# A change to a kernel

A Trainium2 kernel in Tile. Each change is traced through the code before it is run; then its result is given, and at the end why.

## The inputs

From the reference program:

~~~python
D_MODEL = 1024
BATCH = 1
SEQ = 512
DEPTH = 1
DEC_BATCH = 1
DEC_SEQ = 2048
PAST_LEN = 128
HEAD_DIM = 64
DIFF_HEADS = D_MODEL // (4 * HEAD_DIM)
DIFF_VDIM = 2 * HEAD_DIM
DIFF_WIDTH = DIFF_HEADS * DIFF_VDIM
SWA_HEADS = D_MODEL // (2 * HEAD_DIM)
SWA_KV_HEADS = SWA_HEADS // 4
SWA_GROUP = SWA_HEADS // SWA_KV_HEADS
SWA_WIDTH = SWA_HEADS * HEAD_DIM
MIX_WIDTH = DIFF_WIDTH + SWA_WIDTH
WINDOW = 128
BLOCK = 128
QBLOCK = 128
N_EXPERTS = 16
EXPERT_FF = 1024
CAPACITY_FACTOR = 2
ROPE_THETA = 10000.0
EPS = 1e-6
W_DQ = DIFF_HEADS * 2 * HEAD_DIM
W_DK = DIFF_HEADS * 2 * HEAD_DIM
W_DV = DIFF_WIDTH
W_SQ = SWA_HEADS * HEAD_DIM
W_SK = SWA_KV_HEADS * HEAD_DIM
W_SV = SWA_KV_HEADS * HEAD_DIM
IN_WIDTH = W_DQ + W_DK + W_DV + W_SQ + W_SK + W_SV
kernel_name = "hymba_diff_band_gqa_expert_choice_encoder"
_drawn_inputs = setup_inputs
def setup_inputs(seed: int = 0) -> dict:
    key = jax.random.key(seed)
    ks = jax.random.split(key, 24)
    f32 = jnp.float32
    nrm = lambda k, shape, s: jax.random.normal(k, shape, f32) * s
    gain = lambda k, shape: 1.0 + 0.05 * jax.random.normal(k, shape, f32)
    return {
        "x_prompt": nrm(ks[0], (BATCH, SEQ, D_MODEL), 1.0),
        "x_sample": nrm(ks[1], (DEC_BATCH, DEC_SEQ, D_MODEL), 1.0),
        "attn_norm": gain(ks[2], (DEPTH, D_MODEL)),
        "w_in": nrm(ks[3], (DEPTH, D_MODEL, IN_WIDTH), D_MODEL ** -0.5),
        "diff_q_norm": gain(ks[4], (DEPTH, HEAD_DIM)),
        "diff_k_norm": gain(ks[5], (DEPTH, HEAD_DIM)),
        "lambda_q1": nrm(ks[6], (DEPTH, HEAD_DIM), 0.1),
        "lambda_k1": nrm(ks[7], (DEPTH, HEAD_DIM), 0.1),
        "lambda_q2": nrm(ks[8], (DEPTH, HEAD_DIM), 0.1),
        "lambda_k2": nrm(ks[9], (DEPTH, HEAD_DIM), 0.1),
        "diff_subln": gain(ks[10], (DEPTH, DIFF_VDIM)),
        "swa_q_norm": gain(ks[11], (DEPTH, HEAD_DIM)),
        "swa_k_norm": gain(ks[12], (DEPTH, HEAD_DIM)),
        "swa_sink": nrm(ks[13], (DEPTH, SWA_HEADS), 0.5),
        "w_out": nrm(ks[14], (DEPTH, MIX_WIDTH, D_MODEL), MIX_WIDTH ** -0.5),
        "ffn_norm": gain(ks[15], (DEPTH, D_MODEL)),
        "w_router": nrm(ks[16], (DEPTH, D_MODEL, N_EXPERTS), D_MODEL ** -0.5),
        "w_gate": nrm(ks[17], (DEPTH, N_EXPERTS, D_MODEL, EXPERT_FF), D_MODEL ** -0.5),
        "w_up": nrm(ks[18], (DEPTH, N_EXPERTS, D_MODEL, EXPERT_FF), D_MODEL ** -0.5),
        "w_down": nrm(ks[19], (DEPTH, N_EXPERTS, EXPERT_FF, D_MODEL), EXPERT_FF ** -0.5),
    }
def setup_inputs(seed=0):
    import zlib
    import numpy as np
    out = dict(_drawn_inputs(seed))
    spreads = {}
    factors = {'lambda_q1': 87.24,
     'lambda_k2': 100.924,
     'swa_q_norm': 6.672,
     'swa_k_norm': 8.0,
     'swa_sink': 8.0,
     'lambda_k1': 3.313}
    for name, (base, spread) in spreads.items():
        noise = np.random.default_rng([zlib.crc32(name.encode()), seed]).standard_normal(out[name].shape)
        drawn = base * np.exp(spread * noise) if base else spread * noise
        out[name] = __import__('jax').numpy.asarray(drawn.astype(out[name].dtype))
    for name, factor in factors.items():
        out[name] = (out[name] * factor).astype(out[name].dtype)
    return out
~~~

## The kernel

This version passes the check below. Parts that the changes do not touch are left out, as marked.

~~~python
import math
from contextlib import ExitStack
import concourse.bass as bass
import concourse.tile as tile
from concourse import mybir
from concourse.masks import make_identity
F32 = mybir.dt.float32
F32R = mybir.dt.float32r
BF = mybir.dt.bfloat16
I32 = mybir.dt.int32
AF = mybir.ActivationFunctionType
OP = mybir.AluOpType
AX = mybir.AxisListType.X
PSUM = bass.MemoryType.PSUM
DRAM = bass.MemoryType.DRAM
P = 128
D = 1024
KD = D // P
HD = 64
NS, NP = 16, 4
# ... lines 21 to 23 left out
E = 16
CS, CP = 256, 64
# ... lines 26 to 62 left out
        after = [[] for _ in range(n)]
# ... lines 64 to 92 left out
def hybrid_encoder_kernel(tc, a, out_s, out_p):
    nc = tc.nc
    ctx = ExitStack()
    def pool(stack, name, bufs=1, space=None, side=None):
# ... lines 97 to 102 left out
    with ctx:
# ... lines 104 to 117 left out
        ident = cst.tile([P, P], F32, name="ident")
        ones = cst.tile([P, P], BF, name="ones")
# ... lines 120 to 126 left out
        pid_i = cst.tile([P, NS], I32, name="pid_i")
# ... lines 128 to 146 left out
        with ExitStack() as st:
# ... lines 148 to 157 left out
            ps = pool(st, "psA", 2, PSUM)
# ... lines 159 to 207 left out
            def rope_1(z, G, tab, b, sq_first=True, eng=nc.gpsimd):
# ... lines 209 to 218 left out
                nc.vector.tensor_tensor(t2[:, :n].rearrange("p (g t d) -> p g t d", t=2, d=32),
                                        z.rearrange("p (g t d) -> p g t d", t=2, d=32)[:, :, ::-1, :],
                                        gs[:, pb, :].rearrange("p (t d) -> p t d", t=2)[:, None].to_broadcast([P, G, 2, 32]),
                                        op=OP.mult)
                eng.tensor_tensor(t1[:, :n], t1[:, :n], t2[:, :n], op=OP.add)
# ... lines 224 to 226 left out
            def rope_2(r):
# ... lines 228 to 230 left out
                nc.vector.tensor_reduce(ss[:, :G], sq[:, :n].rearrange("p (g d) -> p g d", d=HD), axis=AX, op=OP.add)
                nc.vector.tensor_scalar(ss[:, :G], ss[:, :G], 1.0 / HD, epsx_all[:, b:b + 1], op0=OP.mult, op1=OP.add)
# ... lines 233 to 237 left out
            def rope_b(r, eng=nc.vector):
                t1, f, G = r
                v = t1[:, :G * HD].rearrange("p (g d) -> p g d", d=HD)
                eng.tensor_tensor(v, v, f[:, :G, None].to_broadcast([P, G, HD]), op=OP.mult)
            def split_pairs(pk, q, n):
                for h in range(n):
                    nc.tensor.transpose(pk[:, h, :], q[:, h * P:(h + 1) * P], ident)
                hl = wk.tile([P, HEADS, 2, P], F32R, name="hl")
                nc.scalar.activation(hl[:, :n, 0, :], pk[:, :n], AF.Copy)
# ... lines 247 to 253 left out
            def zt(tag="z"):
                return ps.tile([P, 512], F32, name=tag, tag=tag)
            def mm_k(z, xhl, w, k, n=512):
                mm3(z, xhl[0][:, k, :], xhl[1][:, k, :], w[0][k][:, :n], w[1][k][:, :n], k == 0, k == KD - 1)
            def proj(z, xhl, w, n=512, at=None):
                for k in range(KD):
                    mm_k(z, xhl, w, k, n)
                    if at is not None:
                        at(k)
# ... lines 263 to 272 left out
            make_identity(nc, ident)
            jp_i = one.tile([P, P], I32, name="jp_i")
            nc.gpsimd.iota(jp_i, pattern=[[1, P]], base=0, channel_multiplier=-1)
            io_i = one.tile([P, CS], I32, name="io_i", tag="misc")
            nc.gpsimd.iota(io_i, pattern=[[1, CS]], base=0, channel_multiplier=0)
            nc.gpsimd.iota(pid_i, pattern=[[0, NS]], base=0, channel_multiplier=1)
            nc.gpsimd.iota(bid_i, pattern=[[1, NS]], base=0, channel_multiplier=0)
            Z, R, X = {}, {}, {}
# ... lines 281 to 353 left out
            def consts_1():
                nc.vector.tensor_scalar(tri, jp_i, 0.0, None, op0=OP.is_gt)
                nc.vector.memset(ones, 1.0)
                nc.vector.tensor_copy(iota_s, io_i)
                nc.vector.tensor_copy(iota_p[:, :CP], io_i[:, :CP])
                nc.vector.tensor_copy(iota_p[:, CP:], io_i[:, :CP])
# ... lines 360 to 365 left out
            def consts_2(lam):
                nc.vector.tensor_scalar(nsink, nsink, -1.0, None, op0=OP.mult)
                nc.vector.tensor_scalar(subln8, subln8, 1.0 - LAM_INIT, None, op0=OP.mult)
                lam_e = one.tile([P, 2], F32, name="lam_e")
                for i in range(2):
                    nc.vector.tensor_mul(lam[:, 2 * i], lam[:, 2 * i], lam[:, 2 * i + 1])
                    nc.vector.tensor_reduce(lam_e[:, i:i + 1], lam[:, 2 * i], axis=AX, op=OP.add)
                nc.scalar.activation(lam_e, lam_e, AF.Exp)
                nc.vector.scalar_tensor_tensor(neglam, lam_e[:, 1:2], -LAM_INIT, lam_e[:, 0:1],
                                               op0=OP.add, op1=OP.subtract)
# ... lines 376 to 431 left out
            def values(b, z):
                v = wk.tile([P, 512], F32, name="vv", tag="vv")
                nc.scalar.activation(v, z, AF.Copy, scale=rstd_all[:, b:b + 1])
# ... lines 435 to 447 left out
            nc.vector.tensor_scalar(mask3[:, 0:P], jp_i, 0.0, NEG, op0=OP.is_lt, op1=OP.mult)
            nc.vector.tensor_scalar(mask3[:, 2 * P:], jp_i, 0.0, NEG, op0=OP.is_gt, op1=OP.mult)
            def store_k(b):
                t1, f, G = RK[b]
                kd = smp.tile([P, 2, 2, HD], F32, name="kd", bufs=2)
                nc.vector.tensor_tensor(kd, t1.rearrange("p (g d) -> p g d", d=HD)[:, :, None].to_broadcast([P, 2, 2, HD]),
                                        f[:, :G, None, None].to_broadcast([P, 2, 2, HD]), op=OP.mult)
                RK[b] = kd
            def store_k2(b):
                pk = ps1.tile([P, HEADS, P], F32, name="pk", tag="pk")
                for g in range(2):
                    nc.tensor.transpose(pk[:, g, :], RK[b][:, g].rearrange("p r d -> p (r d)"), ident)
                sl = b % RING
                tok = slice(sl * P, (sl + 1) * P)
                nc.scalar.activation(skT[:, :, 0, tok], pk[:, :2], AF.Copy)
# ... lines 463 to 469 left out
            def store_qi(b, i):
                half = [slice(r * HD, (r + 1) * HD) for r in range(2)]
                if i == 0:
                    pk = PS[b] = ps1.tile([P, HEADS, P], F32, name="pk", tag="pk")
                    for p in range(HEADS):
                        nc.tensor.transpose(pk[:, p, :], RQ[b][0][:, p * P:(p + 1) * P], ident)
                elif i == 1:
                    SQ[b] = sq2 if b % 2 else smp.tile([P, HEADS, 2, P], F32R, name="sqs", bufs=1)
                    for r in range(2):
                        nc.scalar.activation(SQ[b][half[r], :, r], PS[b][half[r]], AF.Copy)
                else:
                    qs, pk = SQ[b], PS.pop(b)
# ... lines 482 to 488 left out
            def band_s(b, h):
# ... lines 490 to 493 left out
                s = PS[b, h] = ps.tile([P, 3 * P], F32, name="bs")
                nc.tensor.matmul(s[:, :w], SQ[b][:, h, :], skT[:, g, 0, keys], start=True, stop=False)
                nc.tensor.matmul(s[:, :w], SQ[b][:, h, :], skT[:, g, 1, keys], start=False, stop=True)
            def band_m(b, h):
# ... lines 498 to 502 left out
                s = PS.pop((b, h))
                sm = SM[b, h] = smp.tile([P, 3 * P], F32, name="sm", bufs=7)
                nc.vector.tensor_tensor_reduce(sm[:, :w], s[:, :w], mask3[:, m0:m0 + w], scale=1.0,
                                               scalar=NEG, op0=OP.add, op1=OP.max, accum_out=M8[b][:, 4, h:h + 1])
            def band_p(b, c):
                m8 = M8[b]
                hs = slice(2 * c, 2 * c + 2)
                nc.vector.scalar_tensor_tensor(m8[:, 0, hs], m8[:, 4, hs], -SCALE, nsink[:, hs], op0=OP.mult, op1=OP.min)
                nc.vector.tensor_sub(m8[:, 1, hs], m8[:, 0, hs], nsink[:, hs])
            def band_e(b, h):
                w = window(b)[1] * P
                m8 = M8[b]
                sm = SM[b, h]
                nc.scalar.activation(sm[:, :w], sm[:, :w], AF.Exp, bias=m8[:, 0, h:h + 1], scale=SCALE,
                                     accum_out=m8[:, 2, h:h + 1])
# ... lines 518 to 524 left out
            def band_d(b, h):
                w = window(b)[1] * P
                sm = SM[b, h]
                nc.gpsimd.tensor_scalar(sm[:, :w], sm[:, :w], M8[b][:, 3, h:h + 1], 1.0, op0=OP.mult, op1=OP.mult)
            def band_t(b, h):
                nk = window(b)[1]
                p = PS[b, h] = ps.tile([P, 3, P], F32, name="bt")
                sm = SM.pop((b, h))
                for j in range(nk):
                    nc.tensor.transpose(p[:, j, :], sm[:, j * P:(j + 1) * P], ident)
            def band_h(b, h):
                nk = window(b)[1]
                c, i = divmod(h, 2)
                if i == 0:
                    PT[b, c] = ptp.tile([P, 2, 3, 2, P], F32R, name="pt")
                nc.scalar.activation(PT[b, c][:, 0, :nk, i], PS[b, h][:, :nk], AF.Copy)
            def band_l(b, h):
                nk = window(b)[1]
                c, i = divmod(h, 2)
                pt = PT[b, c]
                nc.vector.tensor_sub(pt[:, 1, :nk, i], PS.pop((b, h))[:, :nk], pt[:, 0, :nk, i].bitcast(F32))
            def band_v(b, c):
                lo_b, nk = window(b)
                g = c // 2
                pt = PT.pop((b, c))
# ... lines 550 to 552 left out
                for j in range(nk):
                    for s in range(2):
                        nc.tensor.matmul(PO[b, g][:, c % 2], SV[lo_b + j][:, g], pt[:, s, j],
                                         start=(n == 0), stop=(n == 2 * nk - 1))
                        n += 1
            def band_o(b, g, i):
                po = PO[b, g].rearrange("p c i t -> p (c i) t")
                if i == 0:
                    o = BO[b, g] = wk.tile([P, 4, P], F32, name="bo", tag="vv" if b < NB - 1 else "t2")
                    nc.scalar.activation(o[:HD], po[HD:], AF.Copy)
# ... lines 563 to 568 left out
            def kv_post(b, z):
# ... lines 570 to 572 left out
                nc.scalar.activation(v[:, :, 0], zv, AF.Copy, scale=rstd_all[:, b:b + 1])
                return r1, v, zv
            def kv_post2(b, r1, v, zv):
                nc.vector.scalar_tensor_tensor(v[:, :, 1], zv, rstd_all[:, b:b + 1], v[:, :, 0].bitcast(F32),
                                               op0=OP.mult, op1=OP.subtract)
# ... lines 578 to 581 left out
            def next_x(b, i):
# ... lines 583 to 586 left out
                nc.scalar.activation(xh[:, k], xr[b][:, k], AF.Copy)
# ... lines 588 to 590 left out
            def at(dt, f, *args):
                events.append((clock[0] + dt, len(events), f, args))
            def tick(dt):
                clock[0] += dt
                while True:
                    due = [e for e in events if e[2] is not None and e[0] <= clock[0]]
# ... lines 597 to 601 left out
            def part_k(b):
# ... lines 603 to 605 left out
                at(3, kv_post2, b, *kv)
                at(14, store_k, b)
                at(22, store_k2, b)
            def part_q(b):
# ... lines 610 to 612 left out
                at(10, rope_q, b, r1)
                at(14, lambda: rope_b(RQ[b], nc.gpsimd))
                at(34, store_q, b)
# ... lines 616 to 619 left out
            def band_ops(b, h):
                c, g, odd = h // 2, h // 4, h % 2
                s, m, t, pt, po, o = (b, h, "s"), (b, h, "m"), (b, h, "t"), (b, c, "pt"), (b, g, "po"), (b, g, "o")
                pm = [(b, i, "m") for i in (h - 1, h)]
                m8 = (b, "m8", c)
                ops = [(1, "pe", 0.32, [("q", b)], [s], ("bs", 2, s), band_s, h),
                       (1, "dve", 0.47, [s], [m], [("sm", 7, m)] + ([("m8", 2, (b, "m8"))] if h == 0 else []), band_m, h)]
# ... lines 627 to 633 left out
                ops += [(30, "pe", 0.33, [m], [t], ("bt", 2, t), band_t, h),
                        (30, "act", 0.45, [t], [pt], None if odd else ("pt", 2, pt), band_h, h),
                        (30, "dve", 0.47, [t], [pt], None, band_l, h)]
                if odd:
                    ops.append((38, "pe", 0.66, [pt], [po], ("po", 1, po) if c % 2 == 0 else None, band_v, c))
# ... lines 639 to 642 left out
            def band(b):
                for h in range(8):
                    for dt, _, _, _, _, _, f, *args in band_ops(b, h):
                        at(5 * h + dt, f, b, *args)
            def drain():
                left = {(f, args) for _, _, f, args in events if f is not None}
# ... lines 649 to 665 left out
            for b in range(1, NB):
                if b + 2 < NB:
                    xr[b + 2] = load_xr(b + 2)
                if b + 1 < NB:
                    for i in range(4):
                        at(4 + 8 * i, next_x, b + 1, i)
# ... lines 672 to 682 left out
        with ExitStack() as st:
# ... lines 684 to 707 left out
            def load_prompt(h):
                t = pp.tile([P, 6, NP * P], F32R, name="ph")
# ... lines 710 to 714 left out
                v = pp.tile([P, NP, P], F32, name="pv")
# ... lines 716 to 718 left out
            class Unit:
                small = False
                def __init__(u, n, h, i):
                    u.n, u.h, u.i, u.nb = n, h, i, NP if u.small else NS
# ... lines 723 to 737 left out
                def m(u, j):
# ... lines 739 to 741 left out
                    nc.vector.tensor_reduce(m[:, j % 2:j % 2 + 1], u.S[j], axis=AX, op=OP.max)
                    if j % 2:
                        nc.vector.tensor_scalar(m[:, 2:], m[:, 0:1], m[:, 1:2], -SCALE, op0=OP.max, op1=OP.mult)
                def exp(u, j):
                    c, half = divmod(j, 2)
                    if j == 0:
                        u.pr = {}
                        u.sm = wk.tile([P, 2, 2], F32, name="csum")
                    if half == 0:
                        u.pr[c] = pp.tile([P, NS * P], F32, name=f"p{c}", bufs=3 - c)
                    nc.scalar.activation(u.pr[c][:, half * 1024:(half + 1) * 1024], u.S.pop(j), AF.Exp,
                                         bias=u.mx[:, c, 2:], scale=SCALE, accum_out=u.sm[:, c, half:half + 1])
                def sums(u):
                    u.r = wk.tile([P, 2], F32, name="cr")
                    nc.vector.tensor_add(u.r, u.sm[:, :, 0], u.sm[:, :, 1])
                    u.ratio()
                def ratio(u):
                    u.rs = wk.tile([P, 2], F32, name="crs")
                    nc.vector.reciprocal(u.rs, u.r)
                    nc.vector.scalar_tensor_tensor(u.r[:, 1:2], u.r[:, 0:1], neglam, u.rs[:, 1:2], op0=OP.mult, op1=OP.mult)
                def combine_v(u):
                    p0, p1 = (u.pr[c][:, :VW] for c in range(2))
                    nc.vector.scalar_tensor_tensor(p0, p1, u.r[:, 1:2], p0, op0=OP.mult, op1=OP.add)
                def combine_p(u, i):
                    p0, p1 = (u.pr[c] if u.small else u.pr[c][:, VW:] for c in range(2))
                    if i == 0:
                        nc.gpsimd.tensor_scalar(p1, p1, u.r[:, 1:2], 1.0, op0=OP.mult, op1=OP.mult)
                    else:
                        nc.gpsimd.tensor_tensor(p0, p0, p1, op=OP.add)
                def t(u, g):
                    u.pt = ps1.tile([P, 4, P], F32, name="cpt")
                    for j in range(4):
                        kb = 4 * g + j
                        nc.tensor.transpose(u.pt[:, j, :], u.pr[0][:, kb * P:(kb + 1) * P], ident)
                def tc(u, g):
                    if g == 0:
                        u.aT = pp.tile([P, u.nb, P], F32, name="aT", bufs=2)
                    nc.scalar.activation(u.aT[:, 4 * g:4 * g + 4, :], u.pt, AF.Copy)
                def pv(u, g):
                    if g == 0:
                        u.po = ps1.tile([P, 512], F32, name="cpo")[:, :P]
                    for j in range(4):
                        kb = 4 * g + j
                        nc.tensor.matmul(u.po, u.aT[:, kb, :], u.values(kb), start=(kb == 0), stop=(kb == u.nb - 1))
                def fin(u, i):
                    if i == 0:
                        u.o = wk.tile([P, P], F32, name="co")
                        nc.vector.tensor_scalar(u.o, u.po, u.rs[:, 0:1], None, op0=OP.mult)
                    elif i == 1:
                        u.ss = wk.tile([P, 3], F32, name="css")
                        nc.scalar.activation(wk.tile([P, P], F32, name="csq", bufs=2), u.o, AF.Square,
                                             accum_out=u.ss[:, 0:1])
                    elif i == 2:
                        nc.vector.tensor_scalar(u.ss[:, 1:2], u.ss[:, 0:1], 1.0 / P, EPS, op0=OP.mult, op1=OP.add)
                    elif i == 3:
                        pow_mhalf(u.ss[:, 2:3], u.ss[:, 1:2], 1)
                    else:
                        nc.vector.scalar_tensor_tensor(u.o, u.o, u.ss[:, 2:3], subln8, op0=OP.mult, op1=OP.mult)
# ... lines 800 to 802 left out
                def plan(u, pl):
# ... lines 804 to 813 left out
                    op("r", "dve", 0.5, u.sums, r=p, w=[r[0]])
# ... lines 815 to 818 left out
                def plan_out(u, op, v, p):
                    t, a, o, f = (u, "t"), (u, "a"), (u, "o"), (u, "f")
                    for g in range(u.nb // 4):
# ... lines 822 to 826 left out
                    late = u.h == HEADS - 1 and u.i >= u.nb - 4
                    op("f", "pool" if late else "sp", 1.1 if late else 0.1, u.store, late, r=[f], w=[("st", u.n)])
            class Prompt(Unit):
# ... lines 830 to 834 left out
                def m(u):
                    u.mx = wk.tile([P, 2], F32, name="pmx")
                    nc.vector.tensor_reduce(u.mx, u.S, axis=AX, op=OP.max)
                    nc.vector.tensor_scalar(u.mx, u.mx, -SCALE, None, op0=OP.mult)
# ... lines 839 to 842 left out
                def exp(u):
                    u.pr = [pp.tile([P, NP * P], F32, name=f"p{c}") for c in range(2)]
                    u.r = wk.tile([P, 2], F32, name="cr")
                    for c in range(2):
                        nc.scalar.activation(u.pr[c], u.S[:, c], AF.Exp, bias=u.mx[:, c:c + 1], scale=SCALE,
                                             accum_out=u.r[:, c:c + 1])
                def start(u):
                    u.q()
                    u.m()
                    at(2, u.exp)
                    at(3, u.ratio)
                    for i in range(2):
                        at(3, u.combine_p, i)
                    at(11, u.t, 0)
                    at(11, u.tc, 0)
                    at(12, u.pv, 0)
                    for i, dt in enumerate((12, 12, 14, 14, 16)):
                        at(dt, u.fin, i)
                    at(16, u.store, False)
# ... lines 862 to 867 left out
            def split_wo_h(c, h, k):
                if h == k == 0:
                    new_wo(c)
                nc.scalar.activation(wo[c][:, 0, 4 * h + k], wo_raw[c, h][:, k * 512:(k + 1) * 512], AF.Copy)
# ... lines 872 to 890 left out
            def first_t():
                MT[0] = mt_tiles()
                first["t"] = ps1.tile([P, 4, P], F32, name="cpt")
                for k in range(4):
                    nc.tensor.transpose(first["t"][:, k, :], MX[0][0][:, k * P:(k + 1) * P], ident)
            def first_split(i):
                src = first["t"] if i < 2 else MX[0][1]
                hi, lo = (t[:, i // 2 * 4:i // 2 * 4 + 4] for t in MT[0])
                if i % 2 == 0:
                    nc.scalar.activation(hi, src, AF.Copy)
# ... lines 901 to 908 left out
            H, N2, NT_, MT, MX, RT, first = ({} for _ in range(7))
# ... lines 910 to 919 left out
            plan_queries(*stream.pop(0))
            plan_keys(0)
            plan_values(0)
            plan_queries(*stream.pop(0))
            plan_keys(1)
            late = NS * (HEADS - 1)
            for h in range(HEADS):
                for i in range(NS):
# ... lines 928 to 933 left out
                    if i % 4 == 3 and stream:
                        plan_queries(*stream.pop(0))
# ... lines 936 to 940 left out
                for h in range(2):
                    raw = ("wr", c, h)
                    pl.op(-1, "load", 3, load_wo, c, h, w=[raw], ring=("wr", 2, raw))
                    for k in range(0 if c else 4):
                        hi, n = ("wh", h, k), late + 4 + 4 * h + k
                        pl.op(n, "act", 0.6, split_wo_h, c, h, k, r=[raw, ("wh", 0, 0)], w=[hi], ring=None if h + k else ("kd0", 1, hi))
                        pl.op(n, "pool", 1.25, split_wo_l, c, h, k, nc.gpsimd, r=[raw, hi], w=[("wl", h, k)])
            for k in range(KD):
                pl.op(late + NS + 8, "pe", 0.64, first_out, k, r=[("wl", 1, 3), ("ms", 3 if k > 3 else 1)], w=["out"],
                      ring=None if k else ("s", 3, "out"))
            pl.op(late + NS + 8, "dve", 0.6, first_add, r=["out", "mx"])
            pl.run()
        affs = keep.tile([P, NS, E], F32, name="affs")
        affp = keep.tile([P, NP, E], F32, name="affp")
        slots = keep.tile([P, NS, E], F32, name="slots")
        slotp = keep.tile([P, NP, E], F32, name="slotp")
        auxs = keep.tile([P, NS, E, 5], BF, name="auxs")
        auxp = keep.tile([P, NP, E, 5], BF, name="auxp")
# ... lines 959 to 1001 stand in the diff
            cnt = wk.tile([P, E], BF, name="cnt" + nm, bufs=1)
            with nc.allow_low_precision(reason="sums of at most sixteen ones are exact"):
                nc.vector.tensor_reduce(cnt, m[:, 0].rearrange("p b e -> p e b"), axis=AX, op=OP.add)
            yield
            s0 = cnt_ps()[:, :2 * nb * E].rearrange("p (s b e) -> p s b e", s=2, e=E)
            nc.tensor.matmul(s0, tri, m, start=True, stop=False)
            for d in range(1, nb):
                nc.tensor.matmul(s0[:, :, d:], ones, m[:, :, :nb - d], start=False, stop=False)
            nc.tensor.matmul(s0[:, 1], ones, cnt[:, None, :].to_broadcast([P, nb, E]), start=False, stop=True)
            sel = wk.tile([P, 2, nb, E], F32, name="sel" + nm, bufs=1)
            for s in range(2):
                nc.vector.scalar_tensor_tensor(sel[:, s], s0[:, s], -4096.0, m[:, s], op0=OP.add, op1=OP.mult)
            nc.vector.scalar_tensor_tensor(slot, sel[:, 0], 4096.0, sel[:, 1], op0=OP.add, op1=OP.add)
            yield
        def places(aux, nb):
            nc.gpsimd.tensor_copy(aux[:, :, :, 0], pid_i[:, :nb, None].to_broadcast([P, nb, E]))
            nc.gpsimd.tensor_copy(aux[:, :, :, 1], bid_i[:, :nb, None].to_broadcast([P, nb, E]))
        def gate_parts(aff, aux, nb, nm):
            r = tk.tile([P, nb, E], F32, name="gres" + nm, bufs=1)
            nc.gpsimd.tensor_copy(aux[:, :, :, 2], aff)
            yield
            nc.gpsimd.tensor_sub(r, aff, aux[:, :, :, 2])
            yield
            nc.gpsimd.tensor_copy(aux[:, :, :, 3], r)
            yield
            nc.gpsimd.tensor_sub(r, r, aux[:, :, :, 3])
            yield
            nc.gpsimd.tensor_copy(aux[:, :, :, 4], r)
            yield
# ... lines 1031 to 1047 left out
        def w_split(part=None):
            if raws:
# ... lines 1050 to 1053 left out
                if part is None:
                    split_w(hi, lo, raw)
                else:
                    cs = slice(part * 512, (part + 1) * 512)
                    nc.scalar.activation(hi[:, cs], raw[:, cs], AF.Copy)
                    nc.gpsimd.tensor_sub(lo[:, cs], raw[:, cs], hi[:, cs].bitcast(F32))
                if part is None or part == 3:
                    raws.pop(0)
        NT = NTOK
        groups = [(0, P), (P, P), (2 * P, CP)]
        class Exp:
            pass
        def onehot_s(x, b0=0, b1=NS):
            if b0 == 0:
                oh = wrw.tile([P, 2048], F32, name="wraw").bitcast(BF) if x.e == 0 else wkE.tile([P, NS * CS], BF, name="oh", bufs=1)
                x.oh = oh.rearrange("p (b c) -> p b c", b=NS)
            for b in range(b0, b1):
                nc.vector.tensor_scalar(x.oh[:, b, :], iota_s, slots[:, b, x.e:x.e + 1], None, op0=OP.is_equal)
        def onehot_p(x):
            x.ohp = wkE.tile([P, NP, 2 * CP], BF, name="ohp", bufs=1)
            for b in range(NP):
                nc.vector.tensor_scalar(x.ohp[:, b, :], iota_p, slotp[:, b, x.e:x.e + 1], None, op0=OP.is_equal)
        def pick(x, g0, g1):
            e = x.e
            if g0 == 0:
                x.idx = tk.tile([P, 3], I32, name="idx", bufs=3)
                x.gate = tk.tile([P, 3], F32, name="gate", bufs=3)
                x.xes = {}
            pa = cnt_ps()
            pav = pa[:, :24].rearrange("p (g c) -> p g c", g=3)
            for gi in range(g0, g1):
                nb = NS if gi < 2 else NP
                for b in range(nb):
                    lhs = x.oh[:, b, gi * P:(gi + 1) * P] if gi < 2 else x.ohp[:, b, :]
                    rhs = (auxs if gi < 2 else auxp)[:, b, e, :]
                    nc.tensor.matmul(pav[:, gi, :5], lhs, rhs, start=(b == 0), stop=(b == nb - 1))
            gs = slice(g0, g1)
            ax = tk.tile([P, 3, 5], F32, name="ax", bufs=2)
            nc.vector.tensor_copy(ax[:, gs], pav[:, gs, :5])
            nc.vector.scalar_tensor_tensor(x.idx[:, gs], ax[:, gs, 1], float(P), ax[:, gs, 0], op0=OP.mult, op1=OP.add)
            nc.vector.tensor_reduce(x.gate[:, gs], ax[:, gs, 2:5], axis=AX, op=OP.add)
            if x.e == 0 and g0 == 0:
                xs = wrw.tile([P, 2048], F32, name="wraw")
            for gi in range(g0, g1):
                n = groups[gi][1]
                if x.e == 0 and gi < 2:
                    xe = x.xes[gi] = xs[:, gi * D:(gi + 1) * D]
                else:
                    xe = x.xes[gi] = wkE.tile([P, D], F32, name=f"xe{gi}", bufs=1)
                nc.gpsimd.indirect_dma_start(
                    out=xe[:n, :], out_offset=None, in_=(n2s_d if gi < 2 else n2p_d)[:, :],
                    in_offset=bass.IndirectOffsetOnAxis(ap=x.idx[:n, gi:gi + 1], axis=0))
        X = []
        for e in range(E):
            x = Exp()
# ... lines 1109 to 1115 stand in the diff
            pick(x, 0, 2)
        rest = ExitStack()
        pp = pool(rest, "hD", 2, side="right")
        with ExitStack() as st:
            wp = pool(st, "wD")
            wk = pool(st, "wkD", 2)
            ps = pss = ps1 = pool(st, "psD", 1, PSUM)
            def small_ps():
                return ps.tile([P, 512], F32, name="cpo")
            def cnt_ps():
                return ps.tile([P, 2, 512], F32, name="s")[:, 0]
            ffn_g = wp.tile([P, D], F32, name="ffn_g")
            wrr = wp.tile([P, KD, E], F32, name="wrr")
            wrh = tk.tile([P, KD, 2, E], F32R, name="wrh")
            def split_m(mx):
                hi, lo = mt_tiles()
                pt = ps.tile([P, 4, P], F32, name="cpt")
                for k in range(4):
                    nc.tensor.transpose(pt[:, k, :], mx[0][:, k * P:(k + 1) * P], ident)
                split_w(hi[:, :4], lo[:, :4], pt)
                nc.scalar.activation(hi[:, 4:], mx[1], AF.Copy)
# ... lines 1137 to 1140 left out
            def split_n(b):
                src = N2[b]
                pt = ps.tile([P, KD, P], F32, name="dpt")
                for k in range(KD):
                    nc.tensor.transpose(pt[:, k, :], src[:, k * P:(k + 1) * P], ident)
                hi = wk.tile([P, KD, P], F32R, name="nth", bufs=1)
                lo = wk.tile([P, KD, P], F32R, name="ntl", bufs=1)
                split_w(hi, lo, pt)
                NT_[b] = hi, lo
            def where(b):
                return (out_s, n2s_d, b, affs) if b < NS else (out_p, n2p_d, b - NS, affp)
            def outproj(b, c):
                mh, ml = MT[b]
                cs = slice(c * 512, (c + 1) * 512)
                o = ps.tile([P, 512], F32, name="do", bufs=2)
# ... lines 1156 to 1160 left out
            def norm2(b):
                out, n2d, r, aff = where(b)
# ... lines 1163 to 1165 left out
                n2 = tk.tile([P, D], F32, name="n2")
                nc.scalar.activation(n2, h, AF.Square, accum_out=s[:, 0:1])
                nc.vector.tensor_scalar(s[:, 1:2], s[:, 0:1], 1.0 / D, EPS, op0=OP.mult, op1=OP.add)
                pow_mhalf(s[:, 2:3], s[:, 1:2], 1)
                if slow(b):
                    nc.scalar.activation(n2, h, AF.Copy, scale=s[:, 2:3])
                    nc.gpsimd.tensor_mul(n2, n2, ffn_g)
                else:
                    nc.vector.scalar_tensor_tensor(n2, h, s[:, 2:3], ffn_g, op0=OP.mult, op1=OP.mult)
                nc.sync.dma_start(n2d[r * P:(r + 1) * P, :], n2)
                N2[b] = n2
            def router(b, pr=None):
                nh, nl = NT_[b]
                pr = small_ps() if pr is None else pr
                for j, n in enumerate((nh, nl)):
                    for k in range(KD):
                        nc.tensor.matmul(pr[:2 * E, :P], wrh[:, k].rearrange("p s e -> p (s e)"), n[:, k, :],
                                         start=(j == 0 and k == 0), stop=(j == 1 and k == KD - 1))
                lt = tk.tile([2 * E, P], F32, name="lt")
                nc.scalar.activation(lt, pr[:2 * E, :P], AF.Copy)
                RT[b] = pr, lt
            def router_2(b):
                out, n2d, r, aff = where(b)
                pr, lt = RT.pop(b)
                nc.tensor.transpose(pr[:, P:P + 2 * E], lt, ident[:2 * E, :2 * E])
                lg = tk.tile([P, E], F32, name="lg", bufs=2)
                sm = tk.tile([P, 4], F32, name="dsm", bufs=2)
                nc.vector.tensor_copy(lg, pr[:, P + E:P + 2 * E])
                nc.vector.tensor_add(lg, lg, pr[:, P:P + E])
                nc.vector.tensor_reduce(sm[:, 0:1], lg, axis=AX, op=OP.max)
                nc.vector.tensor_scalar(sm[:, 1:2], sm[:, 0:1], -1.0, None, op0=OP.mult)
# ... lines 1197 to 1202 stand in the diff
                for k in range(4):
# ... lines 1204 to 1210 stand in the diff
                    try:
                        next(gens[0])
                    except StopIteration:
# ... lines 1214 to 1222 stand in the diff
                if b + 1 < NB:
                    load_res(b + 1)
                if b == 0:
                    for j in range(HEADS * NP):
                        at(14 + 18 * j, lambda j=j: Prompt(0, j // NP, j % NP).start())
                    for h in range(2, HEADS):
                        at(72 * h - 50, load_prompt, h)
                if b == NS + 1:
                    rest.close()
                    wsp = pool(ctx, "wsE", 3, side="right")
                if b >= 1:
                    if slow(b - 1):
                        at(12, split_n, b - 1)
# ... lines 1236 to 1246 stand in the diff
                    at(14, next, parts, None)
                if b == 2:
                    at(3, places, auxs, NS)
                    at(9, places, auxp, NP)
                if NS < b < NB - 1:
                    for i in range(4):
                        at(1 + 4 * i, w_split, i)
                if b == 0:
                    tick(8)
                else:
                    outproj(b, 0)
                if b >= 1 and not slow(b - 1):
                    split_n(b - 1)
                tick(1)
                if b + 1 < NB:
                    MT[b + 1] = split_m(MX[b + 1])
                tick(1)
                outproj(b, 1)
                norm2(b)
# ... lines 1266 to 1268 left out
            while gens:
                slot()
        stay.close()
        pst = pool(ctx, "psT", 1, PSUM)
        def cnt_ps():
            return pst.tile([P, 512], F32, name="cnt")
        with ExitStack() as st:
            wk = wkE = pool(st, "wkE", 2)
            xp = pool(st, "xE", 2)
            ps = pool(st, "psE", 2, PSUM)
# ... lines 1279 to 1281 left out
            def first_turn(x, q):
                if q < 4:
                    pt = ps.tile([P, 2, 2 * P], F32, name="pt0", tag=f"gu{q % 2}")
                    ks, ts = slice(2 * q, 2 * q + 2), slice(0, 2 * P)
                else:
                    pt = ps.tile([P, KD, CP], F32, name="pt0", tag="dn")
                    ks, ts = slice(0, KD), slice(2 * P, NT)
                for i, k in enumerate(range(ks.start, ks.stop)):
                    for gi, (t0, n) in enumerate(groups):
                        if ts.start <= t0 < ts.stop:
                            t0 -= ts.start
                            nc.tensor.transpose(pt[:, i, t0:t0 + n], x.xes[gi][:n, k * P:(k + 1) * P], ident[:n, :n])
                if q == 4:
                    x.xp = xp.tile([P, KD, 2 * CP], F32R, name="xp", bufs=1)
                    x.hp = xp.tile([P, KD, 2 * CP], F32R, name="hp", bufs=1)
                    split_w(x.xp[:, :, :CP], x.xp[:, :, CP:], pt)
                else:
                    split_w(x.xh[:, ks, ts], x.xl[:, ks, ts], pt)
            def turn(x, k):
                if k == 0:
                    new_x(x)
                pt = ps.tile([P, 512], F32, name="pt", bufs=1)
                for gi, (t0, n) in enumerate(groups):
                    nc.tensor.transpose(pt[:, t0:t0 + n], x.xes[gi][:n, k * P:(k + 1) * P], ident[:n, :n])
                nc.scalar.activation(x.xh[:, k, :], pt[:, :NT], AF.Copy)
                nc.vector.tensor_sub(x.xl[:, k, :], pt[:, :NT], x.xh[:, k, :].bitcast(F32))
            def gate_up(x, f, n, mid, step):
                wh, wl = split.pop((x.e, f))
# ... lines 1310 to 1312 left out
                for s in range(2):
                    p = ps.tile([P, 512], F32, name=f"gu{s}")
                    for k in range(KD):
                        mm3(p[:, :n], wh[:, s, k, :], wl[:, s, k, :], x.xh[:, k, :n], x.xl[:, k, :n], k == 0, k == KD - 1)
                        step()
# ... lines 1318 to 1323 left out
                nc.scalar.activation(x.hh[:, f, :n], hr[:, :n], AF.Copy)
# ... lines 1325 to 1327 left out
            def gate_up_p(x, f):
                wh, wl = (w.rearrange("p (s k f) -> p k s f", s=2, f=P) for w in split.pop((x.e, f)))
                p = ps.tile([P, 512], F32, name="dn")[:, :2 * P]
# ... lines 1331 to 1333 left out
                g = x.g = wk.tile([P, 2 * P], F32, name="gup", bufs=1)[:CP]
                nc.scalar.activation(g, p[CP:], AF.Copy)
                nc.vector.tensor_add(g, g, p[:CP])
            def gate_up_p2(x, f):
                pt = ps.tile([P, 512], F32, name="pt0", tag="dn")
                for s in range(2):
                    nc.tensor.transpose(pt[:, s * CP:(s + 1) * CP], x.g[:, s * P:(s + 1) * P], ident[:CP, :CP])
                hr = wk.tile([P, NT], F32, name="hr")[:, :CP]
                nc.scalar.activation(hr, pt[:, :CP], AF.Silu)
                nc.vector.tensor_mul(hr, hr, pt[:, CP:2 * CP])
                nc.scalar.activation(x.hp[:, f, :CP], hr, AF.Copy)
                nc.vector.tensor_sub(x.hp[:, f, CP:], hr, x.hp[:, f, :CP].bitcast(F32))
            def down_p(x, half):
                if half == 0:
                    x.yp = tk.tile([P, D], F32, name="n2")
                p = ps.tile([P, 512], F32, name="dn")
                for q in range(2):
                    wh, wl = split.pop((x.e, FC + 2 * half + q))
# ... lines 1352 to 1357 left out
                nc.vector.tensor_scalar(x.yp[:, half * 512:(half + 1) * 512], p, x.gate[:, 2:3], None, op0=OP.mult)
            def down(x, half, ngr=3, step=lambda: None):
                ws = [split.pop((x.e, FC + 2 * half + q)) for q in range(2)]
                if half == 0:
                    x.ys = [wk.tile([P, D], F32, name=f"y{gi}", bufs=1) for gi in range(ngr)]
                for gi in range(ngr):
                    p = ps.tile([P, 512], F32, name="dn")
                    for f in range(KD):
# ... lines 1366 to 1374 left out
                        step()
                    if gi != 1 or ngr == 2:
                        w_split()
                        w_load()
                    nc.vector.tensor_scalar(x.ys[gi][:, half * 512:(half + 1) * 512], p, x.gate[:, gi:gi + 1], None, op0=OP.mult)
            def scatter(idx, y, out):
                nc.gpsimd.indirect_dma_start(out=out, out_offset=bass.IndirectOffsetOnAxis(ap=idx, axis=0),
                                             in_=y, in_offset=None, compute_op=OP.add)
            def scatter_s(x):
                for gi in range(2):
                    scatter(x.idx[:, gi:gi + 1], x.ys[gi], out_s)
            def scatter_p(x, y):
                for hf in range(2):
                    scatter(x.idx[:CP, 2:3], y[hf * CP:(hf + 1) * CP, :], out_p)
            def last_block(x, y):
                b = NB - 1
                hi, lo = (xp.tile([P, KD, NT], F32R, name=n)[:, :, :P] for n in ("xeh", "xel"))
                for g in range(2):
                    pt = ps.tile([P, 4, P], F32, name="pt0", tag="dn")
                    for k in range(4):
                        nc.tensor.transpose(pt[:, k, :], N2[b][:, (4 * g + k) * P:(4 * g + k + 1) * P], ident)
                    split_w(hi[:, 4 * g:4 * g + 4], lo[:, 4 * g:4 * g + 4], pt)
                NT_[b] = hi, lo
                yield
                router(b, ps.tile([P, 512], F32, name="pt", bufs=1))
                yield
# ... lines 1401 to 1407 stand in the diff
                pick(x, 2, 3)
                onehot_p(y)
                yield
                pick(y, 0, 2)
                yield
                yield
                first_turn(x, 4)
                yield
                pick(y, 2, 3)
                yield
                yield
                yield
                for k in range(KD):
                    turn(y, k)
                    yield
            def new_h(x):
                x.hh = xp.tile([P, KD, NT + CP], F32R, name="hh", bufs=1)
                x.hl = xp.tile([P, KD, 2 * P], F32R, name="hl", bufs=1)
            x, y = X[:2]
# ... lines 1427 to 1434 left out
            for f in range(FC):
                for t in (4, 12):
                    at(t, next, lb, None)
                for i in range(4):
                    at(2 + 4 * i, w_split, i)
                at(15, w_load)
                gate_up(x, f, 2 * P, lambda: None, lambda: tick(1))
            for half in range(2):
                for t in range(2, 33, 5):
                    at(t, next, lb, None)
# ... lines 1445 to 1448 left out
            for e in range(1, E):
# ... lines 1450 to 1452 left out
                for f in range(FC):
                    def mid():
                        if y is not None and f >= 4:
# ... lines 1456 to 1458 left out
                        if y is not None and f == 0:
                            onehot_s(y)
                            onehot_p(y)
                        if y is not None and f == 2:
# ... lines 1463 to 1468 left out
                    if y is not None and f >= 4:
# ... lines 1470 to 1483 left out
_OUTS = [((NP * P, D), "float32"), ((NS * P, D), "float32")]
def _layout(inputs):
    import numpy as np
    v = {k: np.asarray(x) for k, x in inputs.items()}
    x = np.ascontiguousarray(np.concatenate([v["x_sample"][0], v["x_prompt"][0]], axis=0))
# ... lines 1489 to 1497 left out
    gu = np.stack([v["w_gate"][0], v["w_up"][0]], axis=0)
# ... lines 1499 to 1502 left out
    ang = np.concatenate([ang, ang], axis=-1).astype(np.float64)
    sgn = np.where(np.arange(HD) < HD // 2, -1.0, 1.0)
# ... lines 1505 to 1507 left out
def kernel(**inputs):
    import numpy as np
    import concourse.bacc as bacc
    from concourse.bass_utils import run_bass_kernel_spmd
# ... lines 1512 to 1522 left out
~~~

## The check

Each version is built for the chip and then run in the instruction-level simulator with its race detector on. The run must end, and the outputs must be finite and agree with the reference within bounds. A version can fail by a data race, a semaphore race, a deadlock, NaN or inf, wrong values, a read of memory that it has not written, or a refusal by the build. The simulator fills memory that was never written with NaN and refuses most reads of bytes that still belong to an earlier tile. Tile gives a tile its slot at its first write; tiles of one tag take their slots in the order in which the code first writes them, while other ready work may be reordered; a deadlock over slots is found when the kernel is built. The race detector takes semaphore waits and drains, with what follows from them, as order. Queue order serves between TensorE's matmuls and transposes, except in the row-tile case below; on another engine it does not order a compute instruction's write after an earlier compute instruction's read, whatever the distance. It also counts as data races, when nothing orders them, two engines on one PSUM bank and 32-partition quadrant, reads included; two matmuls from different row tiles of one tiling mode into one bank and quadrant; and two Pool instructions in which different Q7 cores both read or both write the same 16 partitions, the cores being counted from each operand's start partition. A wait on an engine's compute instruction covers its earlier compute instructions. Most reads of SBUF or PSUM bytes last written under another tensor's name are refused, padding included.

## Change 1, to the kernel above

~~~diff
--- before.py
+++ after.py
@@ -959,43 +959,54 @@
         tk = pool(ctx, "topk", side="right")
         bits = 3
         nj = (1 << bits) - 1
-        steps = tk.tile([P, 30 // bits, nj], I32, name="steps")
-        def choose(aff, slot, nb, C, nm):
+        ni = 30 // bits
+        Q = nj * E
+        affsT = tk.tile([P, NS * P], F32, name="affsT")
+        affpT = tk.tile([P, NP * P], F32, name="affpT")
+        flags = tk.tile([P, NS * P], mybir.dt.uint8, name="flags")
+        steps = tk.tile([P, ni], I32, name="steps")
+        same = tk.tile([P, Q], BF, name="same")
+        def choose_consts():
+            d = wk.tile([P, Q], I32, name="same_i", bufs=1)
+            nc.gpsimd.iota(d, pattern=[[1, Q]], base=0, channel_multiplier=-1)
+            nc.vector.tensor_scalar(d, d, E - 1, None, op0=OP.bitwise_and)
+            nc.vector.tensor_scalar(same, d, 0.0, None, op0=OP.is_equal)
+            nc.vector.tensor_scalar(steps, pid_i[:, :ni], 4, None, op0=OP.arith_shift_right)
+            nc.vector.tensor_scalar(steps, steps, 1.0, None, op0=OP.add)
+            for i in range(ni):
+                nc.vector.tensor_scalar(steps[:, i:i + 1], steps[:, i:i + 1], 30 - bits * (i + 1), None,
+                                        op0=OP.logical_shift_left)
+        def choose(aff, affT, slot, nb, C, nm):
             wk = tk
-            th = wk.tile([P, E], I32, name="th" + nm, bufs=1)
-            cand = wk.tile([P, nj, E], I32, name="cand" + nm, bufs=1)
-            cmp = wk.tile([P, 8 * nb * E], BF, name="cmp" + nm, bufs=1)
-            cmp = cmp[:, :nj * nb * E].rearrange("p (j b e) -> p j b e", j=nj, b=nb)
-            t = wk.tile([P, nj, E], F32, name="t" + nm, bufs=1)
-            r = wk.tile([P, E], I32, name="r" + nm, bufs=1)
-            base = wk.tile([P, nj, E], I32, name="base" + nm, bufs=1)
+            th = wk.tile([P, 1], I32, name="th" + nm, bufs=1)
+            cand = wk.tile([P, 1], I32, name="cand" + nm, bufs=1)
+            base = wk.tile([P, 1], I32, name="base" + nm, bufs=1)
+            r = wk.tile([P, 1], I32, name="r" + nm, bufs=1)
+            cnt = wk.tile([P, 1], F32, name="cn" + nm, bufs=1)
+            ge = wk.tile([P, 1], BF, name="ge" + nm, bufs=1)
             nc.vector.memset(th, 0)
-            cf = cand.bitcast(F32)
-            def over(x):
-                return x[:, None, :].to_broadcast([P, nj, E])
-            for i in range(30 // bits):
+            for i in range(ni):
                 bit = 30 - bits * (i + 1)
-                step = steps[:, i, :, None].to_broadcast([P, nj, E])
-                if i == 0:
-                    nc.vector.tensor_tensor(cand, over(th), step, op=OP.bitwise_or)
-                else:
-                    nc.vector.tensor_tensor(cand, over(r), base, op=OP.bitwise_or)
-                nc.vector.tensor_tensor(cmp, aff[:, None].to_broadcast([P, nj, nb, E]),
-                                        cf[:, :, None, :].to_broadcast([P, nj, nb, E]), op=OP.is_ge)
                 if i:
-                    nc.vector.tensor_tensor(th, th, r, op=OP.bitwise_or)
+                    nc.vector.tensor_scalar(cand[:Q], base[:Q], r[:Q], None, op0=OP.bitwise_or)
+                cf = (cand if i else steps[:, :1]).bitcast(F32)
+                nc.vector.tensor_scalar(flags[:Q, :nb * P], affT[:Q], cf[:Q], None, op0=OP.is_ge, op1=OP.add, accum_out=cnt[:Q])
+                if i:
+                    nc.vector.tensor_scalar(th[:Q], th[:Q], r[:Q], None, op0=OP.bitwise_or)
                 if bit:
-                    nc.vector.tensor_tensor(base, over(th), steps[:, i + 1, :, None].to_broadcast([P, nj, E]),
-                                            op=OP.bitwise_or)
+                    nc.vector.tensor_scalar(base[:Q], th[:Q], steps[:Q, i + 1:i + 2], None, op0=OP.bitwise_or)
+                nc.vector.tensor_scalar(ge[:Q], cnt[:Q], float(C), float(1 << bit), op0=OP.is_ge, op1=OP.mult)
                 yield
-                cv = cnt_ps()[:, :nj * E].rearrange("p (j e) -> p j e", e=E)
-                for b in range(nb):
-                    nc.tensor.matmul(cv, ones, cmp[:, :, b, :], start=(b == 0), stop=(b == nb - 1))
-                nc.vector.tensor_scalar(t, cv, float(C), float(1 << bit), op0=OP.is_ge, op1=OP.mult)
-                with nc.allow_low_precision(reason="sums of at most seven equal powers of two are exact"):
-                    nc.vector.tensor_reduce(r, t.rearrange("p j e -> p e j"), axis=AX, op=OP.add)
-            nc.vector.tensor_tensor(th, th, r, op=OP.bitwise_or)
-            thb = th.bitcast(F32)[:, None, :].to_broadcast([P, nb, E])
+                cv = cnt_ps()
+                nc.tensor.matmul(cv[:Q, :1], same[:Q], ge[:Q], start=True, stop=True)
+                nc.vector.tensor_copy(r[:Q], cv[:Q, :1])
+            nc.vector.tensor_scalar(th[:Q], th[:Q], r[:Q], None, op0=OP.bitwise_or)
+            yield
+            pt = cnt_ps()
+            nc.tensor.transpose(pt[:, :Q], th.bitcast(F32)[:Q].to_broadcast([Q, P]), ident[:Q, :Q])
+            thb = wk.tile([P, E], F32, name="thb" + nm, bufs=1)
+            nc.vector.tensor_copy(thb, pt[:, :E])
+            thb = thb[:, None, :].to_broadcast([P, nb, E])
             m = wk.tile([P, 2, nb, E], BF, name="gteq" + nm, bufs=1)
             nc.vector.tensor_tensor(m[:, 0], aff, thb, op=OP.is_gt)
             nc.vector.tensor_tensor(m[:, 1], aff, thb, op=OP.is_equal)
@@ -1109,7 +1120,7 @@
             x.e = e
             X.append(x)
         def first_sample(x):
-            yield from choose(affs, slots, NS, CS, "s")
+            yield from choose(affs, affsT, slots, NS, CS, "s")
             for b in range(0, NS, 8):
                 onehot_s(x, b, b + 8)
                 yield
@@ -1197,6 +1208,13 @@
                 nc.scalar.activation(lg, lg, AF.Exp, bias=sm[:, 1:2], accum_out=sm[:, 2:3])
                 nc.vector.reciprocal(sm[:, 3:4], sm[:, 2:3])
                 nc.vector.tensor_scalar(aff[:, r, :], lg, sm[:, 3:4], None, op0=OP.mult)
+                many = RT[b] = tk.tile([P, nj, E], F32, name="many", bufs=1)
+                nc.vector.tensor_scalar(many, lg[:, None, :].to_broadcast([P, nj, E]), sm[:, 3:4], None, op0=OP.mult)
+            def router_3(b, pt=None):
+                out, n2d, r, aff = where(b)
+                pt = small_ps() if pt is None else pt
+                nc.tensor.transpose(pt[:Q, :P], RT.pop(b).rearrange("p j e -> p (j e)"), ident)
+                nc.scalar.activation((affsT if b < NS else affpT)[:Q, r * P:(r + 1) * P], pt[:Q, :P], AF.Copy)
             bcast_row(ffn_g, a["ffn_norm"], D)
             nc.sync.dma_start(wrr, a["w_router"].rearrange("(k p) e -> p k e", p=P))
             for h in range(2):
@@ -1204,7 +1222,7 @@
                     split_wo_h(1, h, k)
                     split_wo_l(1, h, k, nc.vector)
             split_w(wrh[:, :, 0, :], wrh[:, :, 1, :], wrr)
-            SLOTS = (3, 8, 12, 17), (3, 8, 12, 17), (2, 6, 10, 12, 14, 17)
+            SLOTS = (2, 7, 12, 17), (4, 9, 14), (1, 6, 11, 14, 16, 17)
             gens = []
             def slot():
                 if gens:
@@ -1214,9 +1232,7 @@
                         gens.pop(0)
             for h in range(2):
                 load_prompt(h)
-            for i in range(30 // bits):
-                for j in range(nj):
-                    at(40 + i, nc.gpsimd.memset, steps[:, i, j:j + 1], (j + 1) << (30 - bits * (i + 1)))
+            at(40, choose_consts)
             for b in range(NB):
                 if b + 2 < NB:
                     MX[b + 2] = load_mx(b + 2)
@@ -1236,11 +1252,15 @@
                     t = 15 if slow(b - 1) else 13
                     at(t, router, b - 1)
                     at(t + 2, router_2, b - 1)
+                    if b < NS:
+                        at(t + 7, router_3, b - 1)
                     if b == NS:
                         gens.append(first_sample(X[0]))
                         parts = gate_parts(affs, auxs, NS, "s")
+                        at(17, router_3, b - 1)
                         at(17, slot)
                 if b > NS:
+                    at(1, router_3, b - 2) if b > NS + 1 else None
                     for t in SLOTS[b - NS - 1]:
                         at(t, slot)
                     at(9, next, parts, None)
@@ -1401,7 +1421,9 @@
                 router_2(b)
                 for _ in gate_parts(affp, auxp, NP, "p"):
                     pass
-                yield from choose(affp, slotp, NP, CP, "p")
+                router_3(b, ps.tile([P, 512], F32, name="pt", bufs=1))
+                yield
+                yield from choose(affp, affpT, slotp, NP, CP, "p")
                 onehot_p(x)
                 onehot_s(y)
                 yield
~~~

### Trace

1. The hunks, in order.
 - Hunk 959: `steps` becomes `[P, ni]`. New `affsT` `[P, 2048]`, `affpT` `[P, 512]`, `flags`, `same` and `choose_consts` appear. `choose` is rewritten so that partition 16j+e holds candidate j of expert e.
 - Hunk 1109: `affsT` is passed to the sample's `choose`.
 - Hunk 1197: `router_2` also writes `many` (one slot) into `RT[b]`. `router_3` transposes it through tag `cpo` into 128 columns of `affsT` or `affpT`.
 - Hunk 1204: `SLOTS` is altered.
 - Hunk 1214: the memsets of `steps` give way to `at(40, choose_consts)`.
 - Hunk 1236: `router_3` is scheduled inside the block loop.
 - Hunk 1401: `last_block` calls `router_3(b, ...)`, gains a yield and passes `affpT`.

2. Constants. `iota` gives q-p in `d`, and `d & 15` is 0 exactly where q and p share an expert, negative values included. So `same[p,q]` is 1 for equal experts. `steps` is (p>>4)+1 shifted left by 27, 24, ..., 0. For p=0..111 the first column is 1<<27 to 7<<27, and the last is 1 to 7. `pid_i[:, :ni]` is 10 of 16 columns. The shift of 0 at i=9 is harmless. The operands are int32 in SBUF. Raw-bit mode keeps an immediate as a raw pattern, as the Trainium skill says in its page on DVE scalar operands; how the builder encodes the Python ints 4 and 15 is not printed. Both constants are issued around the third block, long before block 16 reads them.

3. Does one search trip compute the same threshold? At i=0, `cf` is `steps[:, :1]` viewed as fp32. The compare against `affT[:Q]` (112 × 2048) writes `flags[:Q, :2048]`, and the add accumulates into `cnt`. `ge` becomes 0 or 2^27, exact in bf16. The matmul has K=112, M=112, N=1, and `cv[q]` sums at most seven equal powers, at most 7·2^27, exact in fp32. `tensor_copy` turns that into int32 `r`.
 At i=1, `cand = base | r`, with `base = th | steps[:, 1]`, built before the previous count. `th |= r` comes after `cand`, and the next `base` reads the new `th`. At i=5 the bit is 12 and the same order holds. At i=9 the bit is 0, no `base` is made, and `r` is merged after the loop. Every read of `base`, `r` and `cand` has its writer in the preceding trip. The recurrence holds.

4. Final transpose. The input `th.bitcast(F32)[:Q].to_broadcast([Q, P])` is 112 × 128, the identity is 112 × 112 and the output `pt[:, :Q]` is 128 × 112. Columns 0..15 are candidate row 0 of the sixteen experts, and all seven j rows hold the same `th`. `thb` therefore matches the old shape and value. It is copied to SBUF before use, so the two compares have SBUF inputs.

5. `router_3` itself. `many` is 128 × 7 × 16, and its transpose fills `pt[:112, :128]`, 512 bytes in a 2 KiB bank. ScalarE reads PSUM and writes SBUF, both legal. `many` is multiplied by the same `sm[:, 3:4]` as `aff`, so the rows match the values compared later for equality. Could the single `cpo` slot cycle? The new tile has only its own transpose and copy, and needs nothing from a later `cpo` tile. Could the single `many` slot be stuck? For early blocks the reader is 5 ticks after the writer, ahead of the next block's `router_2`. Neither closes a cycle.

6. Who writes each 128-column piece of `affsT`? For b=1..15, `at(t + 7, router_3, b - 1)` covers blocks 0..14. At b=16, `at(17, router_3, b - 1)` covers block 15 and is registered before `at(17, slot)`. `router_2(15)` is at t+2, 15 or 17, and is registered earlier still. All 16 pieces are present before the sample's first trip.

7. Who writes each piece of `affpT`? The prompt blocks are 16, 17, 18 and 19: NS=16, NP=4, and `SLOTS[b - NS - 1]` has three entries for b=17, 18, 19.
 - b=17: `b > NS + 1` is false, so there is no call.
 - b=18: `router_3(16)`, columns 0..127.
 - b=19: `router_3(17)`, columns 128..255.
 - `last_block`, b = NB-1 = 19: `router_3(19)`, columns 384..511.
 Block 18 has `router(18)` and `router_2(18)` at b=19, which leave `RT[18]` as `many`. Is there a `router_3(18)` anywhere? The `b < NS` line cannot reach it, `b - 2` would need b=20, and `last_block` uses b=19 only.

8. Could a left-out line make that call? The function name is new in this diff, so an untouched line of the passing kernel cannot be calling it. The hunk offsets agree: hunk 1236 grows from 11 to 15 lines, moving the offset from 16 to 20, and the next hunk is 1401 → 1421, also 20. No changed line hides between. The gap stands: `affpT[:112, 256:384]` has no writer.

9. Is the gap read? `choose(affp, affpT, slotp, NP, CP, "p")` has nb=4. Its first trip issues `tensor_scalar(flags[:Q, :512], affT[:Q], ...)`, where `affT[:Q]` is all 512 columns. Columns 256..383 are included on every one of the ten trips. The bytes are either never written, hence NaN, or remain under an earlier tensor's name. If such a read were let through, `is_ge` on NaN would probably count nothing and the prompt's thresholds would be wrong, but the unwritten read comes before that.

10. Remaining places. `last_block` now yields 32 times: 3 before `choose`, 13 in it, 16 after. The old count was 30. The visible calls are 16 in the f loop and 14 in the two halves, 30 in all. Whether lines 1427-1434 or 1445-1448 make further calls or drain `lb` is left out, so late `turn(y, k)` calls stay open. The `SLOTS` entries only move generator trips, and `while gens: slot()` finishes the sample's generator.

11. Space. Added are about 8192 + 2048 + 2048 bytes for `affsT`, `affpT` and `flags`, plus `many`, `same` and small tiles. Removed are 4096 + 1024 for `cmp`, plus bytes of the smaller search tiles and of `steps`. Growth is near 5 KiB per partition. The total cannot be formed from the printed lines, so a refusal stays possible but unshown.

12. Weighing. The search arithmetic, the shapes and the sample path hold. The certain fault is the missing transpose of prompt block 18: one quarter of `affpT` is read by the prompt's first compare without having been written, on every schedule. An unseen space refusal or a builder objection to an immediate ranks below it, as does the two-step shortfall of `lb`. The forecast is a read of unwritten or foreign memory in the prompt's `choose`.

Verdict before the run: it reads memory that it has not written, or goes out of bounds (chance of passing: 4 in 100).

### Result

The version read memory that it had not written, or went out of bounds.

~~~text
RuntimeError: Attempt to read data for sbuf tensor affpT_14508 (id: 1708) accessed memory that's potentially conflicting with
  - vd_11526 (line 700, 
~~~

## Trying a fix

Step 7 found the gap, and step 9 its read. `affpT_14508` is the table without block 18's columns 256..383. `vd_11526`, listed with line 700 before the message is cut, is an earlier tensor on those bytes. Step 10's two-resumption shortfall is mended too.

~~~diff
--- before.py
+++ after.py
@@ -1409,4 +1409,5 @@
             def last_block(x, y):
                 b = NB - 1
+                router_3(b - 1, ps.tile([P, 512], F32, name="pt", bufs=1))
                 hi, lo = (xp.tile([P, KD, NT], F32R, name=n)[:, :, :P] for n in ("xeh", "xel"))
                 for g in range(2):
@@ -1437,6 +1438,4 @@
                 yield
                 pick(y, 2, 3)
-                yield
-                yield
                 yield
                 for k in range(KD):
~~~

`router_3(18)` fills columns 256..383 before `router_2(19)` takes the single `many` slot, so `affpT` is complete. Its `pt` tile needs only its own transpose and copy. Two bare yields fewer bring `last_block` from 32 to 30, the old count, so all eight `turn(y, k)` calls run. No SBUF space is added. The remaining risk is a hidden second fault in the prompt's search or in the two-segment shift of `first_turn(x, 4)`. Chance of passing: 84 in 100.

The patched version passed the check.

The run confirms that `router_3(b - 1, ...)` cures the fault, with all ten search trips kept. The version was not run on a chip. The first try's "Step 10's two-resumption shortfall is mended too" guesses at left-out lines: step 10 had left it open. No run tested the removal of two yields alone; it only moves the `turn(y, k)` calls two resumptions earlier, and is not shown to be needed.

## Why change 1 failed

The deciding rule is the check's: most reads of bytes last written under another tensor's name are refused, and the compare's read of `affpT` is one of them. Before the change no such table stood between the router and the search. `choose` compared `aff` itself, which `router_2` wrote for every block, the last ones included, so no delayed second call could be missing.

A chip would be harmed too: the compare would count leftover bytes, those of `vd` among them, as block 18's affinities, so the prompt's counts and thresholds would rest on garbage (not run).

The trace in hindsight. Step 7 decided it by listing the `router_3` calls for blocks 16 to 19, and step 8 excluded an unseen call. Step 9 left open whether the bytes were unwritten or foreign; the message shows foreign. Step 3 is wrong in one detail: `cand` is written in the same trip that reads it, just before the compare, and only `base` and `r` come from the preceding trip; its conclusion that the recurrence holds stands. Step 12 overstates where it speaks of "the two-step shortfall of `lb`" as given: step 10 had left it open behind lines left out, and the patched version, with 30 yields, does not settle it. The space and immediate doubts of steps 2, 11 and 12 are settled for the build, since the patched version keeps both. Step 2's "around the third block" rested on tick lines left out.

To carry over. When a change fills a buffer piece by piece from calls delayed by one or two loop trips, list every index with the call that writes it. Look above all at the last trips, where the loop ends and another routine takes over, before trusting a reader that spans the whole buffer.
